# A change to a kernel

A Trainium2 kernel in Tile. Each change is traced through the code before it is run; then its result is given, and at the end why.

## The inputs

From the reference program:

~~~python
D_MODEL = 1024
BATCH = 1
SEQ = 1024
DEPTH = 2
GRID_W = 64
CTX_LEN = 256
MIX_WIDTH = D_MODEL
F_GROUPS = 4
F_CH = MIX_WIDTH // 2 // F_GROUPS
F_WIDTH = F_GROUPS * F_CH
H_DIFF = 4
DH = MIX_WIDTH // 2 // H_DIFF // 2
DV = 2 * DH
QK_WIDTH = H_DIFF * 2 * DH
ATT_WIDTH = H_DIFF * DV
F0 = 0
Q0 = F0 + F_WIDTH
K0 = Q0 + QK_WIDTH
V0 = K0 + QK_WIDTH
G0 = V0 + ATT_WIDTH
EVEN_IN = G0 + MIX_WIDTH
CONV_WIDTH = MIX_WIDTH
CONV_K = 3
ODD_IN = 4 * CONV_WIDTH
N_EVEN = (DEPTH + 1) // 2
N_ODD = DEPTH // 2
ROPE_BASE = 10000.0
Q_BLOCK = 128
EPS = 1e-6
ATTN_SCALE = DH ** -0.5
kernel_name = "hybrid_fourier_diffattn_shortconv_dit"
_drawn_inputs = setup_inputs
def setup_inputs(seed: int = 0) -> dict:
    key = jax.random.key(seed)
    ks = jax.random.split(key, 20)
    f32 = jnp.float32
    D = D_MODEL
    nrm = lambda k, shape, s: (jax.random.normal(k, shape, f32) * s)
    return {
        "x": nrm(ks[0], (BATCH, SEQ, D), 1.0),
        "c": nrm(ks[1], (BATCH, D), 1.0),
        "ctx": nrm(ks[2], (BATCH, CTX_LEN, D), 1.0),
        "c_ctx": nrm(ks[3], (D,), 1.0),
        "norm_g": 1.0 + nrm(ks[4], (DEPTH, D), 0.02),
        "ada_w": nrm(ks[5], (DEPTH, D, 3 * D), D ** -0.5),
        "ada_b": nrm(ks[6], (DEPTH, 3 * D), 0.01),
        "even_w_in": nrm(ks[7], (N_EVEN, D, EVEN_IN), D ** -0.5),
        "even_q_norm": 1.0 + nrm(ks[8], (N_EVEN, DH), 0.02),
        "even_k_norm": 1.0 + nrm(ks[9], (N_EVEN, DH), 0.02),
        "even_lambda_q1": nrm(ks[10], (N_EVEN, DH), 0.1),
        "even_lambda_k1": nrm(ks[11], (N_EVEN, DH), 0.1),
        "even_lambda_q2": nrm(ks[12], (N_EVEN, DH), 0.1),
        "even_lambda_k2": nrm(ks[13], (N_EVEN, DH), 0.1),
        "even_subln": 1.0 + nrm(ks[14], (N_EVEN, DV), 0.02),
        "even_w_out": nrm(ks[15], (N_EVEN, MIX_WIDTH, D), MIX_WIDTH ** -0.5),
        "odd_w_in": nrm(ks[16], (N_ODD, D, ODD_IN), D ** -0.5),
        "odd_conv_w": nrm(ks[17], (N_ODD, CONV_K, CONV_WIDTH), CONV_K ** -0.5),
        "odd_w_out": nrm(ks[18], (N_ODD, CONV_WIDTH, D), CONV_WIDTH ** -0.5),
    }
def setup_inputs(seed=0):
    import zlib
    import numpy as np
    out = dict(_drawn_inputs(seed))
    spreads = {}
    factors = {'even_q_norm': 8.0,
     'even_k_norm': 8.0,
     'even_lambda_q1': 8.0,
     'even_lambda_q2': 3.592,
     'even_subln': 7.583}
    for name, (base, spread) in spreads.items():
        noise = np.random.default_rng([zlib.crc32(name.encode()), seed]).standard_normal(out[name].shape)
        drawn = base * np.exp(spread * noise) if base else spread * noise
        out[name] = __import__('jax').numpy.asarray(drawn.astype(out[name].dtype))
    for name, factor in factors.items():
        out[name] = (out[name] * factor).astype(out[name].dtype)
    return out
~~~

## The kernel

This version passes the check below. Parts that the changes do not touch are left out, as marked.

~~~python
from contextlib import ExitStack
import numpy as np
import concourse.bass as bass
import concourse.tile as tile
from concourse import mybir
F32 = mybir.dt.float32
F32R = mybir.dt.float32r
AF = mybir.ActivationFunctionType
ALU = mybir.AluOpType
AX = mybir.AxisListType
PSUM = bass.MemoryType.PSUM
ENG = mybir.EngineType
MANUAL = {ENG.PE, ENG.DVE, ENG.Activation, ENG.Pool}
P = 128
D = 1024
T = 1024
TC = 256
KT = 8
NTC = TC // P
NK = NTC + T // P
NKEY = NK * P
NH = 4
EPS = 1e-6
LAM0 = 0.2
NB = 512
POOLK = 256
S_C, S_G, S_B, S_CW, S_SUB, S_QG, S_KG, S_L = 0, 16, 32, 80, 104, 105, 169, 233
S_N = 489
def block_kernel(tc, A):
# ... lines 30 to 32 left out
    def opn(name, side="left", space=None):
        kw = dict(name=name, bufs=1, side=side, reuse_waits="tile")
        if space is not None:
            kw["space"] = space
        cm = tc.tile_pool(**kw)
        pools[name] = (cm, cm.__enter__())
        return pools[name][1]
    def cls(*names):
        for n in names:
            pools.pop(n)[0].__exit__(None, None, None)
    f32 = lambda t: t.bitcast(F32)
    const = opn("const")
    wp = opn("w")
    hp = opn("h")
    pst = opn("pst", space=PSUM)
    acc = opn("acc", space=PSUM)
# ... lines 49 to 54 left out
    sel, ident = cst[:, 0:2], cst[:, 2:2 + P]
    ones = const.tile([P, P], F32, name="ones")
    nc.vector.memset(ones, 1.0)
    mhalf = const.tile([P, 8], F32, name="mhalf")
# ... lines 59 to 61 left out
    xs = [[None] * KT for _ in range(2)]
    def load_x(half):
        for k in range(KT):
            t = hp.tile([P, NB], F32, name="xt", tag="h", bufs=33)
            nc.sync.dma_start(out=t, in_=A["xT"][k, :, half * NB:(half + 1) * NB])
            xs[half][k] = t
    cs = const.tile([P, KT, 32], F32, name="cs")
# ... lines 69 to 71 left out
    shiftc = [const.tile([P, KT, 2], F32, name=f"shift{L}") for L in range(2)]
    sc = [const.tile([P, KT, 2], F32, name=f"sc{L}") for L in range(2)]
    gate = [const.tile([P, KT], F32, name=f"gate{L}") for L in range(2)]
    bias1 = const.tile([P, 2, KT], F32, name="bias1")
    nc.vector.tensor_scalar(
        out=bias1, in0=small[:, S_B:S_B + 48].rearrange("p (l k) -> p l k", l=2)[:, :, 8:16],
        scalar1=1.0, scalar2=None, op0=ALU.add)
    def ada_load(L, j):
        ts = []
        for q in range(2):
            t = adap.tile([P, 4, NB], F32, name="ada_raw", bufs=3)
            nc.sync.dma_start(out=t, in_=A["ada"][L, j, q])
            ts.append(t)
        return ts
    def ada_mul(L, j, ts=None):
        ts = ts or ada_load(L, j)
        ps = pst.tile([P, NB], F32, name="ps_ada", tag="t", bufs=2)
        for kk in range(2):
            for i in range(4):
                k = 2 * i + kk
                nc.tensor.matmul(ps[32 * i:32 * i + 32, :], lhsT=cs[:, k, :], rhs=ts[k // 4][:, k % 4, :],
                                 start=kk == 0, stop=kk == 1)
        ev = post.tile([P, NB], F32, name="ada_ev", tag="o", bufs=3)
        nc.scalar.copy(out=ev, in_=ps)
        return ev
    def ada_col(L, j, ev):
        ps2 = pst.tile([P, 8], F32, name="ps_col", tag="t", bufs=2)
# ... lines 99 to 102 left out
        if j < 4:
            ks = slice(2 * j, 2 * j + 2)
            nc.vector.tensor_tensor(
                out=shiftc[L][:, ks, :], in0=p3[:, 0:2, :],
                in1=small[:, bb + 2 * j:bb + 2 * j + 2].unsqueeze(2).broadcast_to([P, 2, 2]), op=ALU.add)
            nc.vector.tensor_tensor(
                out=sc[L][:, ks, :], in0=p3[:, 2:4, :],
                in1=bias1[:, L, ks].unsqueeze(2).broadcast_to([P, 2, 2]), op=ALU.add)
            nc.vector.tensor_tensor(
                out=sc[L][:, ks, :], in0=sc[L][:, ks, :],
                in1=small[:, S_G + 8 * L + 2 * j:S_G + 8 * L + 2 * j + 2].unsqueeze(2).broadcast_to([P, 2, 2]),
                op=ALU.mult)
        else:
            ks = slice(4 * (j - 4), 4 * (j - 4) + 4)
# ... lines 117 to 169 stand in the diff
        hi = pool.tile([P, n], F32R, name="hhi", tag=tag, bufs=bufs)
        nc.scalar.copy(out=hi, in_=x)
        lo = pool.tile([P, n], F32R, name="hlo", tag=tag, bufs=bufs)
        eng.tensor_tensor(out=lo, in0=x, in1=f32(hi), op=ALU.subtract)
        return hi, lo
    post = opn("post", "right")
    lw = post.tile([P, 2, 64], F32, name="lw", tag="sqk", bufs=1)
    l4 = small[:, S_L:S_L + 256].rearrange("p (v d) -> p v d", v=4)
    l2 = const.tile([P, 2], F32, name="l2")
    neglam = const.tile([P, 1], F32, name="neglam")
    nc.vector.tensor_mul(out=lw, in0=l4[:, 0:4:2, :], in1=l4[:, 1:4:2, :])
    nc.vector.tensor_reduce(out=l2, in_=lw, op=ALU.add, axis=AX.X)
    nc.scalar.activation(out=l2, in_=l2, func=AF.Exp)
    nc.vector.tensor_sub(out=neglam, in0=l2[:, 1:2], in1=l2[:, 0:1])
    nc.vector.tensor_scalar(out=neglam, in0=neglam, scalar1=-LAM0, scalar2=None, op0=ALU.add)
    g08 = const.tile([P, 1], F32, name="g08")
    nc.vector.tensor_scalar(out=g08, in0=small[:, S_SUB:S_SUB + 1], scalar1=1.0 - LAM0, scalar2=None, op0=ALU.mult)
    rope = wp.tile([P, 2, KT, 64], F32, name="rope", tag="wraw", bufs=2)
    nc.sync.dma_start(out=rope, in_=A["rope"])
    gains = post.tile([P, 2, 64], F32, name="gains")
    nc.vector.tensor_scalar(out=gains[:, 0, :], in0=small[:, S_QG:S_QG + 64], scalar1=0.125, scalar2=None,
                            op0=ALU.mult)
    nc.vector.tensor_copy(out=gains[:, 1, :], in_=small[:, S_KG:S_KG + 64])
    gt = {}
    for w in range(2):
        t1 = post.tile([P, KT, 64], F32, name=f"gt1_{w}")
        nc.gpsimd.tensor_tensor(out=t1, in0=rope[:, 0], in1=gains[:, w:w + 1, :].broadcast_to([P, KT, 64]),
                                op=ALU.mult)
        t2 = post.tile([P, KT, 64], F32, name=f"gt2_{w}")
# ... lines 199 to 201 left out
        for s in range(2):
            for c in range(2):
                nc.gpsimd.tensor_tensor(out=o4[:, :, c, s, :], in0=i4[:, :, c, s, :],
                                        in1=g4[:, c, 1 - s, :].unsqueeze(1).broadcast_to([P, KT, 16]), op=ALU.mult)
        gt[w] = (t1, t2)
    kd = tc.dram_tile((2, 2 * NH, P, NK, P), F32, name="kd")
    qd = tc.dram_tile((2 * NH, P, KT, P), F32, name="qd")
    vd = tc.dram_tile((NH, P, NK, P), F32, name="vd")
    def proj_step(ps, tt, c, k):
        if tt < NTC:
            hh, hl = (a[:, tt * P:(tt + 1) * P] for a in HC[k])
        else:
            half, o = divmod(tt - NTC, 4)
            hh, hl = (a[:, o * P:(o + 1) * P] for a in H[half][k])
        whi, wlo = (w[:, (k % 2) * NB:(k % 2 + 1) * NB] for w in W[(0, 4, 8, 20)[c] + k // 2])
        nc.tensor.matmul(ps, lhsT=hh, rhs=whi, start=k == 0, stop=False)
        nc.tensor.matmul(ps, lhsT=hh, rhs=wlo, start=False, stop=False)
        nc.tensor.matmul(ps, lhsT=hl, rhs=whi, start=False, stop=k == KT - 1)
    def proj_tok(tt, c):
        ps = acc.tile([P, NB], F32, name="ps_tok", tag="acc", bufs=6)
        for k in range(KT):
            proj_step(ps, tt, c, k)
        return ps
    def qk_a(ps, w, tt):
        sq = post.tile([P, NB], F32, name="sqk", bufs=1)
        nc.scalar.activation(out=sq, in_=ps, func=AF.Square)
        s8 = post.tile([P, 8], F32, name="s8", bufs=2)
        nc.vector.tensor_reduce(out=s8, in_=sq.rearrange("p (a d) -> p a d", d=64), op=ALU.add, axis=AX.X)
        nc.gpsimd.tensor_scalar(out=s8, in0=s8, scalar1=1.0 / 64, scalar2=EPS, op0=ALU.mult, op1=ALU.add)
        nc.gpsimd.tensor_tensor(out=s8, in0=s8, in1=mhalf, op=ALU.pow)
        kn = post.tile([P, NB], F32, name="kn", bufs=2)
        k3 = kn.rearrange("p (a d) -> p a d", d=64)
        nc.vector.tensor_tensor(out=k3, in0=ps.rearrange("p (a d) -> p a d", d=64),
                                in1=s8.unsqueeze(2).broadcast_to([P, 8, 64]), op=ALU.mult)
        ctx_ = w == 1 and tt < NTC
        if not ctx_:
            t = tt - NTC
            t1, t2 = gt[w]
            o = post.tile([P, NB], F32, name="ko", tag="o", bufs=3)
            o5 = o.rearrange("p (a c s j) -> p a c s j", a=8, c=2, s=2)
            k5 = kn.rearrange("p (a c s j) -> p a c s j", a=8, c=2, s=2)
            g2 = t2[:, t, :].rearrange("p (c s j) -> p c s j", c=2, s=2)
            for s in range(2):
                nc.vector.tensor_tensor(out=o5[:, :, :, s, :], in0=k5[:, :, :, 1 - s, :],
                                        in1=g2[:, :, s, :].unsqueeze(1).broadcast_to([P, 8, 2, 16]), op=ALU.mult)
            nc.vector.tensor_tensor(out=k3, in0=k3, in1=t1[:, t:t + 1, :].broadcast_to([P, 8, 64]), op=ALU.mult)
        ods = []
        for b in range(2):
            od = post.tile([P, 4, 2, 64], F32, name="od", bufs=4)
            kb = k3[:, 4 * b:4 * b + 4, :]
            if ctx_:
                nc.vector.tensor_tensor(out=od[:, :, 0, :], in0=kb, op=ALU.mult,
                                        in1=gains[:, 1:2, :].broadcast_to([P, 4, 64]))
# ... lines 255 to 257 left out
            nc.scalar.copy(out=od[:, :, 1, :], in_=od[:, :, 0, :])
            ods.append(od)
        return ods, w, tt
    def qk_b(ods, w, tt):
        for b, od in enumerate(ods):
            pt = pst.tile([P, NB], F32, name="ps_t", tag="t", bufs=2)
            for a in range(4):
                nc.tensor.transpose(pt[:, a * P:(a + 1) * P], od[:, a].rearrange("p r d -> p (r d)"), ident)
            th = post.tile([P, NB], F32R, name="th", tag="th", bufs=2)
            nc.scalar.copy(out=th, in_=pt)
            ab = slice(4 * b, 4 * b + 4)
            v = lambda t: t.rearrange("p (a d) -> p a d", a=4)
            if w == 1:
                tl = post.tile([P, NB], F32R, name="tl", tag="tl", bufs=2)
                nc.vector.tensor_sub(out=tl, in0=pt, in1=f32(th))
                nc.sync.dma_start(out=kd[0, ab, :, tt, :].rearrange("a p d -> p a d"), in_=v(f32(th)))
                nc.sync.dma_start(out=kd[1, ab, :, tt, :].rearrange("a p d -> p a d"), in_=v(f32(tl)))
            else:
                nc.vector.tensor_sub(out=th[64:128, :], in0=pt[64:128, :], in1=f32(th[64:128, :]))
# ... lines 277 to 306 stand in the diff
    first = list(range(6))
    accs = [acc.tile([P, NB], F32, name="ps_tok", tag="acc", bufs=6) for _ in first]
    fins = []
    def mod0(j):
        for k in (2 * j, 2 * j + 1):
            HC[k] = modulated(xc[k], TC, 0, k, 1, hcp, "hc", 17)
        for k in (2 * j, 2 * j + 1):
            H[0][k] = modulated(xs[0][k], NB, 0, k, 0, hp, "h", 33)
    def steps(j, tiles):
# ... lines 316 to 343 stand in the diff
    for k in range(KT):
        H[1][k] = modulated(xs[1][k], NB, 0, k, 0, hp, "h", 33, nc.vector if k % 2 else nc.gpsimd)
    adas = [(0, 4), (0, 5)] + [(1, j) for j in range(6)]
    evs = []
    alds = [ada_load(*adas[0])]
    def ada_some():
        if evs:
            ada_col(*evs.pop())
        if adas:
            L, j = adas.pop(0)
# ... lines 354 to 361 stand in the diff
    for tt in range(len(first), NK):
        fins.append(qk_a(proj_tok(tt, 0), 1, tt))
        qk_b(*fins.pop(0))
    wnext(2)
# ... lines 366 to 371 stand in the diff
        nc.sync.dma_start(out=vd[:, :, tt, :].rearrange("h p d -> p h d"),
# ... lines 373 to 389 stand in the diff
        ps = acc.tile([P, NB], F32, name="ps_feat", tag="acc", bufs=6)
        whi, wlo = w
        for k in range(KT):
            a, b = whi[:, k * P:(k + 1) * P], wlo[:, k * P:(k + 1) * P]
            nc.tensor.matmul(ps, lhsT=a, rhs=rhs[half][k][0], start=k == 0, stop=False)
            nc.tensor.matmul(ps, lhsT=a, rhs=rhs[half][k][1], start=False, stop=False)
            nc.tensor.matmul(ps, lhsT=b, rhs=rhs[half][k][0], start=False, stop=k == KT - 1)
        return ps
    def gate_tile(f, pool, bufs=2):
        w = W[12 + f]
        for half in range(2):
            ps = proj_feat(w, H, half)
            s = pool.tile([P, NB], F32, name="sg_o", tag="o", bufs=bufs)
            nc.scalar.activation(out=s, in_=ps, func=AF.Silu)
            nc.sync.dma_start(out=sgd[f, :, half * NB:(half + 1) * NB], in_=s)
            if fins:
                qk_b(*fins.pop(0))
            if evs:
                ada_some()
    gate_tile(0, post, 3)
    cls("post", "hc", "ada")
    fod = tc.dram_tile((4, P, T), F32, name="fod")
    ftab = opn("ftab", "right")
    tabs = ftab.tile([P, 4, 4, NB], F32R, name="tabs")
    for i in range(4):
        nc.gpsimd.dma_start(out=tabs[:, i], in_=A["dft"][i])
    ftx = ftab.tile([P, NB + 2], F32R, name="ftx")
    nc.gpsimd.dma_start(out=ftx, in_=A["dftx"])
    zodd, alt = ftx[:, 0:NB], ftx[:, NB:NB + 2]
    cht = ftab.tile([P, 4, P], F32R, name="cht")
    nc.gpsimd.dma_start(out=cht, in_=A["dftc"])
    ge = opn("ge", "right")
    for f in range(1, KT):
        wnext()
        gate_tile(f, ge)
    wnext(4)
    EO = [ftab.tile([P, 4, NB], F32R, name=f"eo{i}") for i in range(4)]
    for n in range(4):
        psa = proj_tok(NTC + n, 3)
        a = ge.tile([P, NB], F32, name="fa", bufs=2)
        nc.scalar.copy(out=a, in_=psa)
        psb = proj_tok(NTC + n + 4, 3)
        for i, op in enumerate((ALU.add, ALU.subtract)):
            e = ge.tile([P, NB], F32, name=f"fe{i}", bufs=1)
            nc.vector.tensor_tensor(out=e, in0=a, in1=psb, op=op)
            nc.scalar.copy(out=EO[2 * i][:, n, :], in_=e)
# ... lines 436 to 442 stand in the diff
        hi = pool.tile([P, n], F32R, name=name + "h", bufs=bufs)
        nc.scalar.copy(out=hi, in_=src)
        lo = pool.tile([P, n], F32R, name=name + "l", bufs=bufs)
        nc.vector.tensor_sub(out=lo, in0=src, in1=f32(hi))
        return hi, lo
    def fft_a(g):
        cs_ = slice(g * P, (g + 1) * P)
        sg = fev.tile([P, T], F32, name="sgf", bufs=1)
        nc.sync.dma_start(out=sg, in_=sgd[g])
        pc = acc.tile([P, NB], F32, name="ps_gc", tag="acc", bufs=6)
        ps = acc.tile([P, NB], F32, name="ps_gs", tag="acc", bufs=6)
        p5 = pst.tile([P, 8], F32, name="ps_g5", tag="t", bufs=2)
        for i, (pp, th, tl) in enumerate(((pc, 0, 1), (ps, 2, 3))):
            for n in range(4):
                xh, xl = EO[2 * i][:, n, cs_], EO[2 * i + 1][:, n, cs_]
                nc.tensor.matmul(pp, lhsT=xh, rhs=tabs[:, th, n], start=n == 0, stop=False)
                nc.tensor.matmul(pp, lhsT=xh, rhs=tabs[:, tl, n], start=False, stop=False)
                nc.tensor.matmul(pp, lhsT=xl, rhs=tabs[:, th, n], start=False, stop=i == 1 and n == 3)
# ... lines 461 to 463 left out
            if i == 0:
                nc.tensor.matmul(pp, lhsT=EO[2][:, 0, cs_], rhs=zodd, start=False, stop=False)
                nc.tensor.matmul(pp, lhsT=EO[3][:, 0, cs_], rhs=zodd, start=False, stop=True)
        ch, cl = split(fev, pc, NB, "gc", 2)
        sh, sl = split(fev, ps, NB, "gs", 2)
        dh, dl = split(fev, p5[:, 0:2], 2, "g5", 2)
        return g, sg, ch, cl, sh, sl, dh, dl
    def fft_b(g, sg, ch, cl, sh, sl, dh, dl):
        pe = acc.tile([P, NB], F32, name="ps_fe", tag="acc", bufs=6)
        po = acc.tile([P, NB], F32, name="ps_fo", tag="acc", bufs=6)
        p6 = pst.tile([P, 8], F32, name="ps_f5", tag="t", bufs=2)
        for pp, a, b, i, n in ((pe, ch, cl, 0, NB), (po, sh, sl, 2, NB), (p6, dh, dl, 0, 2)):
            nc.tensor.matmul(pp[:, :n], lhsT=cht[:, i], rhs=a, start=True, stop=False)
            nc.tensor.matmul(pp[:, :n], lhsT=cht[:, i + 1], rhs=a, start=False, stop=False)
            nc.tensor.matmul(pp[:, :n], lhsT=cht[:, i], rhs=b, start=False, stop=True)
        e = fev.tile([P, NB], F32, name="fee", bufs=1)
        nc.scalar.copy(out=e, in_=pe)
        fo = fev.tile([P, T], F32, name="fo", bufs=2)
        nc.vector.tensor_sub(out=fo[:, 0:NB], in0=e, in1=po)
        nc.vector.tensor_add(out=fo[:, NB:T], in0=e, in1=po)
        nc.vector.tensor_copy(out=fo[:, NB:NB + 1], in_=p6[:, 0:1])
        nc.vector.tensor_mul(out=fo, in0=fo, in1=sg)
        nc.sync.dma_start(out=fod[g], in_=fo)
    prev = None
    for g in range(5):
        cur = fft_a(g) if g < 4 else None
        if prev is not None:
            fft_b(*prev)
        prev = cur
    man.__exit__(None, None, None)
# ... lines 494 to 499 stand in the diff
    S = [sco.tile([P, 3 * NB], F32, name=f"S{m}") for m in range(2)]
    NG = 2 * NH
    NQ = 4 * NG
    preps, tiles, z0s, groups = {}, {}, {}, {}
    def att_prep(h):
        v = ap_.tile([P, NKEY], F32, name="v", bufs=2)
        ks, qs = [], []
        for m in range(2):
            a = 2 * h + m
            qq = ap_.tile([P, T], F32R, name="qq", bufs=4)
            nc.gpsimd.dma_start(out=qq, in_=qd[a].rearrange("p t d -> p (t d)"))
            kk = [ap_.tile([P, NKEY], F32R, name=n, bufs=4) for n in ("kh", "kl")]
            for i in range(2):
                nc.gpsimd.dma_start(out=kk[i], in_=kd[i, a].rearrange("p t d -> p (t d)"))
            ks.append(kk)
            qs.append(qq)
        nc.sync.dma_start(out=v, in_=vd[h].rearrange("p t d -> p (t d)"))
        preps[h] = (ks, qs, v)
    def score(i, m):
        ks, qs, _ = preps[i // 8]
        q = qs[m][:, (i % 8) * P:(i % 8 + 1) * P]
        for c0, cn in CH:
            kc = slice(c0, c0 + cn)
            nc.tensor.matmul(S[m][:, kc], lhsT=q, rhs=ks[m][0][:, kc], start=True, stop=False)
            nc.tensor.matmul(S[m][:, kc], lhsT=q, rhs=ks[m][1][:, kc], start=False, stop=True)
    def rowmax(i, m):
        nm = av.tile([P, 1], F32, name=f"nm{m}", bufs=2)
# ... lines 527 to 533 stand in the diff
            z = z0s[i // 4][:, i % 4:i % 4 + 1]
        else:
            z = av.tile([P, 1], F32, name="z1", bufs=2)
        nc.scalar.activation(out=p, in_=S[m][:, :NKEY], func=AF.Exp, bias=tiles.pop((i, m, "nm")), accum_out=z)
        tiles[i, m] = (p, z)
    def combine(i):
        p0, z0 = tiles[i, 0]
        p1, z1 = tiles.pop((i, 1))
        c = av.tile([P, 1], F32, name="cc", bufs=2)
        nc.vector.reciprocal(out=c, in_=z1)
        nc.vector.scalar_tensor_tensor(out=c, in0=c, scalar=neglam, in1=z0, op0=ALU.mult, op1=ALU.mult)
        ks = slice(NKEY - POOLK, NKEY)
        if POOLK:
            nc.gpsimd.tensor_tensor(out=p1[:, ks], in0=p1[:, ks], in1=c.broadcast_to([P, POOLK]), op=ALU.mult)
            nc.gpsimd.tensor_tensor(out=p0[:, ks], in0=p0[:, ks], in1=p1[:, ks], op=ALU.add)
        ks = slice(0, NKEY - POOLK)
# ... lines 550 to 556 stand in the diff
        nc.scalar.copy(out=at, in_=pt)
        groups[g, k] = at
    def unit_a(g, k):
        if k == 0:
            groups[g] = pst.tile([P, NB], F32, name="ps_av", tag="t", bufs=2)
        v = preps[g // 2][2]
        nc.tensor.matmul(groups[g], lhsT=v[:, k * P:(k + 1) * P], rhs=groups.pop((g, k)),
                         start=k == 0, stop=k == NK - 1)
    def units(g, what):
        if 0 <= g < NG:
            for w in what.split():
                (unit_t if w[0] == "t" else unit_a)(g, int(w[1:]))
    def fin_a(g):
        f, half = NH + g // 2, g % 2
# ... lines 571 to 579 stand in the diff
        nc.gpsimd.tensor_scalar(out=zz, in0=zz, scalar1=EPS, scalar2=None, op0=ALU.mult)
        groups[g, "f"] = [sg, o, sq, zz]
    def fin_b(g):
        sg, o, sq, zz = groups[g, "f"]
        ps = pst.tile([P, 8], F32, name="ps_ss", tag="t", bufs=2)[:, 0:4]
        for t in range(4):
            nc.tensor.matmul(ps[:, t:t + 1], lhsT=sq[:, t * P:(t + 1) * P], rhs=ones_dv, start=True, stop=True)
        nc.vector.tensor_tensor(out=zz, in0=ps, in1=zz, op=ALU.add)
        nc.gpsimd.tensor_tensor(out=zz, in0=zz, in1=mhalf[:, 0:4], op=ALU.pow)
        dg = av.tile([P, NB], F32, name="odg", bufs=2)
        nc.gpsimd.tensor_tensor(out=dg.rearrange("p (t q) -> p t q", t=4),
                                in0=ident.unsqueeze(1).broadcast_to([P, 4, P]),
                                in1=zz.unsqueeze(2).broadcast_to([P, 4, P]), op=ALU.mult)
        groups[g, "f"].append(dg)
    def fin_c(g):
        dg = groups[g, "f"][4]
        psr = pst.tile([P, NB], F32, name="ps_r", tag="t", bufs=2)
        nc.tensor.matmul(psr, lhsT=ones, rhs=dg, start=True, stop=True)
        groups[g, "f"].append(psr)
    def fin_d(g):
        f, half = NH + g // 2, g % 2
        sg, o, _, _, _, psr = groups.pop((g, "f"))
        nc.vector.scalar_tensor_tensor(out=o, in0=o, scalar=g08, in1=psr, op0=ALU.mult, op1=ALU.mult)
        nc.gpsimd.tensor_tensor(out=o, in0=o, in1=sg, op=ALU.mult)
        yh = yao.tile([P, NB], F32R, name="yh", tag="y", bufs=16)
        nc.scalar.copy(out=yh, in_=o)
        yl = yao.tile([P, NB], F32R, name="yl", tag="y", bufs=16)
        nc.gpsimd.tensor_tensor(out=yl, in0=o, in1=f32(yh), op=ALU.subtract)
# ... lines 608 to 616 stand in the diff
                att_prep(i // 8 + 1)
            if r == 1 and 0 <= g - 2 < NG:
                fin_b(g - 2)
            if on:
                score(i, 0)
            if 0 < i <= NQ:
                expo(i - 1, 1)
            units(g - 1 if r else g - 2, U1[r])
            if r == 0 and 0 <= g - 2 < NG:
                fin_a(g - 2)
            if on:
                rowmax(i, 0)
            if 0 < i <= NQ:
                combine(i - 1)
            if on:
                expo(i, 0)
# ... lines 633 to 702 stand in the diff
            elif i == 1:
                nc.vector.tensor_mul(out=u[:, hs], in0=u[:, hs], in1=ps)
            elif i == 2:
                nc.scalar.activation(out=s[:, hs], in_=ps, func=AF.Silu)
            else:
                nc.vector.tensor_mul(out=b[:, hs], in0=s[:, hs], in1=ps)
        v = cp.tile([P, T], F32, name="v", bufs=1)
        cw = [small[:, S_CW + 3 * ct + i:S_CW + 3 * ct + i + 1] for i in range(3)]
        nc.vector.tensor_scalar(out=v, in0=u, scalar1=cw[1], scalar2=None, op0=ALU.mult)
        for i, pairs in ((0, ((1, 0, 512), (513, 514, 510), (1023, 512, 1))),
                         (2, ((0, 1, 512), (514, 513, 510), (512, 1023, 1)))):
            for d, q, n in pairs:
                nc.vector.scalar_tensor_tensor(out=v[:, d:d + n], in0=u[:, q:q + n], scalar=cw[i],
                                               in1=v[:, d:d + n], op0=ALU.mult, op1=ALU.add)
        for half in range(2):
            nc.vector.tensor_mul(out=v[:, hsl[half]], in0=v[:, hsl[half]], in1=b[:, hsl[half]])
            yh = y1p.tile([P, NB], F32R, name="yh", tag="y", bufs=32)
            nc.scalar.copy(out=yh, in_=v[:, hsl[half]])
            yl = y1p.tile([P, NB], F32R, name="yl", tag="y", bufs=32)
# ... lines 722 to 737 stand in the diff
    b = a.view(np.uint32)
    r = (b + 0x7FF + ((b >> 12) & 1)) & np.uint32(0xFFFFF000)
    return r.astype(np.uint32).view(np.float32)
def _split(a):
    h = _hi(a)
    return h, _hi((a - h).astype(np.float32))
def _constants():
    f = np.float32
    sel = np.zeros((P, 2), f)
    for i in range(4):
# ... lines 748 to 758 left out
    C, S = np.cos(ang), np.sin(ang)
    C[0] = (np.arange(512) % 2 == 0)
    t = []
    for a in (C, S):
        for q in _split(a):
            t.append(q.reshape(4, P, 512).transpose(1, 0, 2))
# ... lines 765 to 773 left out
def _layout(i):
    x = {k: np.asarray(v) for k, v in i.items()}
    d = {}
    d["xT"] = x["x"][0][_PERM].T.reshape(8, P, T)
    d["ctxT"] = x["ctx"][0].T.reshape(8, P, TC)
    col = lambda v: v.reshape(-1, P).T
    rep = lambda v: np.broadcast_to(v.reshape(1, -1), (P, v.size))
    cc = np.stack([x["c"][0], x["c_ctx"]], 1).reshape(8, P, 2).transpose(1, 0, 2).reshape(P, 16)
    cw = x["odd_conv_w"][0].T.reshape(8, P, 3).transpose(1, 0, 2).reshape(P, 24)
# ... lines 783 to 792 left out
    d["wtok"] = np.stack([wi[:, c:c + 512].reshape(4, 2, P, 512).transpose(0, 2, 1, 3).reshape(4, P, 1024)
# ... lines 794 to 801 left out
def kernel(**inputs):
# ... lines 803 to 805 left out
    arrays, A = {}, {}
    for name, a in _layout(inputs).items():
        arrays[f"in_{name}_dram"] = a
        A[name] = nc.dram_tensor(f"in_{name}_dram", a.shape, mybir.dt.from_np(a.dtype), kind="ExternalInput").ap()
    A["out"] = nc.dram_tensor("out_0_dram", (KT, P, T), F32, kind="ExternalOutput").ap()
# ... lines 811 to 817 left out
~~~

## The check

Each version is built for the chip and then run in the instruction-level simulator with its race detector on. The run must end, and the outputs must be finite and agree with the reference within bounds. A version can fail by a data race, a semaphore race, a deadlock, NaN or inf, wrong values, a read of memory that it has not written, or a refusal by the build. The simulator fills memory that was never written with NaN and refuses most reads of bytes that still belong to an earlier tile. Tile gives a tile its slot at its first write; tiles of one tag take their slots in the order in which the code first writes them, while other ready work may be reordered; a deadlock over slots is found when the kernel is built.

## Change 1, to the kernel above

~~~diff
--- before.py
+++ after.py
@@ -117,53 +117,58 @@
             nc.vector.tensor_tensor(
                 out=gate[L][:, ks], in0=p3[:, :, 0],
                 in1=small[:, bb + 16 + 4 * (j - 4):bb + 16 + 4 * (j - 4) + 4], op=ALU.add)
-    wpools = [[wp, 6, 2]]
-    wq, wdone = [], []
-    def wraw(src, n=P * KT):
-        pool, nhi, nraw = wpools[0]
-        wpools.append(wpools.pop(0))
-        raw = pool.tile([P, n], F32, name="wraw", bufs=nraw)
-        nc.sync.dma_start(out=raw, in_=src)
-        wq.append((raw, pool, nhi, n))
-    def wsplit(eng=nc.gpsimd):
-        raw, pool, nhi, n = wq.pop(0)
-        hi = pool.tile([P, n], F32R, name="whi", bufs=nhi)
-        nc.scalar.copy(out=hi, in_=raw)
-        lo = pool.tile([P, n], F32R, name="wlo", bufs=nhi)
-        eng.tensor_tensor(out=lo, in0=raw, in1=f32(hi), op=ALU.subtract)
-        return hi, lo
-    def wload(src, eng=nc.gpsimd):
-        wraw(src)
-        return wsplit(eng)
-    def rms_bcast(pool, acc_sq, n, width, name):
-        nt = n // P
-        ps = pst.tile([P, 8], F32, name="ps_ss", tag="t", bufs=2)
-        for t in range(nt):
-            nc.tensor.matmul(ps[:, t:t + 1], lhsT=acc_sq[:, t * P:(t + 1) * P], rhs=ones[:, 0:1],
-                             start=True, stop=True)
-        rs = pool.tile([P, 8], F32, name="rs", bufs=2)
-        nc.vector.tensor_scalar(out=rs[:, :nt], in0=ps[:, :nt], scalar1=1.0 / width, scalar2=EPS,
-                                op0=ALU.mult, op1=ALU.add)
-        nc.gpsimd.tensor_tensor(out=rs[:, :nt], in0=rs[:, :nt], in1=mhalf[:, :nt], op=ALU.pow)
-        dg = pool.tile([P, NB], F32, name="dg", tag="sqk", bufs=1)
-        for t in range(nt):
-            nc.vector.tensor_scalar(out=dg[:, t * P:(t + 1) * P], in0=ident, scalar1=rs[:, t:t + 1], scalar2=None,
-                                    op0=ALU.mult)
-        psr = pst.tile([P, NB], F32, name="ps_r", tag="t", bufs=2)
-        nc.tensor.matmul(psr[:, :n], lhsT=ones, rhs=dg[:, :n], start=True, stop=True)
-        r = pool.tile([P, NB], F32, name=name, tag="tl", bufs=2)
-        nc.scalar.copy(out=r[:, :n], in_=psr[:, :n])
-        return r
-    def sumsq(pool, tiles, n, eng=nc.vector):
+    wpools = [[wp, 6]]
+    wq, W, wsrc = [], [], []
+    def wraw():
+        if wsrc:
+            raw = wp.tile([P, P * KT], F32, name="wraw", bufs=2)
+            nc.sync.dma_start(out=raw, in_=wsrc.pop(0))
+            wq.append(raw)
+    def wnext(n=1, eng=nc.gpsimd):
+        for _ in range(n):
+            if not wq:
+                return
+            raw = wq.pop(0)
+            pool, nhi = wpools[0]
+            wpools.append(wpools.pop(0))
+            hi = pool.tile([P, P * KT], F32R, name="whi", bufs=nhi)
+            nc.scalar.copy(out=hi, in_=raw)
+            lo = pool.tile([P, P * KT], F32R, name="wlo", bufs=nhi)
+            eng.tensor_tensor(out=lo, in0=raw, in1=f32(hi), op=ALU.subtract)
+            W.append((hi, lo))
+            wraw()
+    def rms_sum(tiles, n, pool):
         a = pool.tile([P, NB], F32, name="ssq", tag="th", bufs=2)
         for k, t in enumerate(tiles):
             if k == 0:
                 nc.scalar.activation(out=a[:, :n], in_=t, func=AF.Square)
             else:
-                s = post.tile([P, NB], F32, name="sq", tag="o", bufs=3)
-                nc.scalar.activation(out=s[:, :n], in_=t, func=AF.Square)
-                eng.tensor_tensor(out=a[:, :n], in0=a[:, :n], in1=s[:, :n], op=ALU.add)
-        return a
+                sq = pool.tile([P, NB], F32, name="sq", tag="o", bufs=3)
+                nc.scalar.activation(out=sq[:, :n], in_=t, func=AF.Square)
+                nc.vector.tensor_add(out=a[:, :n], in0=a[:, :n], in1=sq[:, :n])
+        return token_sums(a, n)
+    def token_sums(a, n):
+        ps = pst.tile([P, 8], F32, name="ps_ss", tag="t", bufs=2)
+        for i in range(n // P):
+            nc.tensor.matmul(ps[:, i:i + 1], lhsT=a[:, i * P:(i + 1) * P], rhs=ones[:, 0:1], start=True, stop=True)
+        return ps
+    def rms_diag(ps, n, pool, tag):
+        nt = n // P
+        rs = const.tile([P, 4], F32, name="rs", bufs=2)
+        nc.vector.tensor_scalar(out=rs[:, :nt], in0=ps[:, :nt], scalar1=1.0 / D, scalar2=EPS,
+                                op0=ALU.mult, op1=ALU.add)
+        nc.gpsimd.tensor_tensor(out=rs[:, :nt], in0=rs[:, :nt], in1=mhalf[:, :nt], op=ALU.pow)
+        dg = pool.tile([P, NB], F32, name="dg", tag=tag[0], bufs=tag[1])
+        nc.vector.tensor_tensor(out=dg[:, :n].rearrange("p (t q) -> p t q", t=nt),
+                                in0=ident.unsqueeze(1).broadcast_to([P, nt, P]),
+                                in1=rs[:, :nt].unsqueeze(2).broadcast_to([P, nt, P]), op=ALU.mult)
+        return dg
+    def rms_rows(dg, n, pool, tag):
+        psr = pst.tile([P, NB], F32, name="ps_r", tag="t", bufs=2)
+        nc.tensor.matmul(psr[:, :n], lhsT=ones, rhs=dg[:, :n], start=True, stop=True)
+        r = pool.tile([P, NB], F32, name="r", tag=tag[0], bufs=tag[1])
+        nc.scalar.copy(out=r[:, :n], in_=psr[:, :n])
+        return r
     def modulated(x, n, L, k, col, pool, tag, bufs, eng=nc.vector):
         nc.scalar.activation(out=x, in_=x, func=AF.Identity, scale=sc[L][:, k, col:col + 1],
                              bias=shiftc[L][:, k, col:col + 1])
@@ -277,30 +282,23 @@
                 nc.sync.dma_start(out=qd[ab, :, tt - NTC, :].rearrange("a p d -> p a d"), in_=v(f32(th)))
     man = tc.manual_schedule(engines={ENG.PE})
     man.__enter__()
-    wsrc = [A["wtok"][c, q] for c in range(3) for q in range(4)] + [A["wg"][f] for f in range(KT)] \
+    wsrc += [A["wtok"][c, q] for c in range(3) for q in range(4)] + [A["wg"][f] for f in range(KT)] \
         + [A["wtok"][3, q] for q in range(4)]
-    W = []
-    def wnext(n=1):
-        for _ in range(n):
-            if wq:
-                W.append(wsplit())
-            if wsrc:
-                wraw(wsrc.pop(0))
     HC = [None] * KT
     H = [[None] * KT for _ in range(2)]
-    def normed(tiles, n, eng=nc.vector):
-        r = rms_bcast(post, sumsq(post, tiles, n, eng), n, D, "r")
+    def normed(tiles, n):
+        r = rms_rows(rms_diag(rms_sum(tiles, n, post), n, post, ("sqk", 1)), n, post, ("tl", 2))
         for t in tiles:
-            eng.tensor_tensor(out=t, in0=t, in1=r[:, :n], op=ALU.mult)
+            nc.vector.tensor_tensor(out=t, in0=t, in1=r[:, :n], op=ALU.mult)
     xc = []
     for k in range(KT):
         t = hcp.tile([P, TC], F32, name="xc", tag="hc", bufs=17)
         nc.sync.dma_start(out=t, in_=A["ctxT"][k])
         xc.append(t)
-    wraw(wsrc.pop(0))
+    wraw()
     load_x(0)
     araw = {0: ada_load(0, 0)}
-    wraw(wsrc.pop(0))
+    wraw()
     araw[1] = ada_load(0, 1)
     normed(xc, TC)
     normed(xs[0], NB)
@@ -316,28 +314,26 @@
         for i in tiles:
             for k in (2 * j, 2 * j + 1):
                 proj_step(accs[i], first[i], 0, k)
-    W.append(wsplit())
+    wnext()
     ev = ada_mul(0, 0, araw[0])
     ada_col(0, 0, ev)
     mod0(0)
-    wraw(wsrc.pop(0))
-    W.append(wsplit())
+    wnext()
     for j in range(4):
         steps(j, (0, 1))
         if j < 3:
             ev = ada_mul(0, j + 1, araw[j + 1])
         if j == 0:
+            load_x(1)
             araw[2] = ada_load(0, 2)
-            load_x(1)
         if j == 1:
-            wraw(wsrc.pop(0))
             araw[3] = ada_load(0, 3)
         steps(j, (2, 3))
         if j < 3:
             ada_col(0, j + 1, ev)
             mod0(j + 1)
         if j in (0, 1):
-            W.append(wsplit())
+            wnext()
         if j == 2:
             normed(xs[1], NB)
         steps(j, (4, 5))
@@ -354,8 +350,6 @@
             evs.append((L, j, ada_mul(L, j, alds.pop())))
             if adas:
                 alds.append(ada_load(*adas[0]))
-    for _ in range(2):
-        wraw(wsrc.pop(0))
     wnext(2)
     for i, tt in enumerate(first):
         fins.append(qk_a(accs[i], 1, tt))
@@ -366,6 +360,8 @@
     for tt in range(NK):
         if tt == 1:
             wnext(2)
+        if tt % 2 == 1:
+            ada_some()
         ps = proj_tok(tt, 1)
         v = post.tile([P, NB], F32, name="vo", tag="o", bufs=3)
         nc.scalar.copy(out=v, in_=ps)
@@ -373,17 +369,15 @@
                           in_=v.rearrange("p (h d) -> p h d", h=NH))
         if fins:
             qk_b(*fins.pop(0))
-        if tt % 2 == 1:
-            ada_some()
     wnext(2)
     for tt in range(NTC, NK):
         if tt == NTC + 1:
             wnext(2)
+        if tt % 2 == 1:
+            ada_some()
         fins.append(qk_a(proj_tok(tt, 2), 0, tt))
         if len(fins) > 2:
             qk_b(*fins.pop(0))
-        if tt % 2 == 1:
-            ada_some()
     wnext(3)
     sgd = tc.dram_tile((KT, P, T), F32, name="sgd")
     def proj_feat(w, rhs, half):
@@ -436,7 +430,12 @@
             nc.vector.tensor_sub(out=EO[2 * i + 1][:, n, :], in0=e, in1=f32(EO[2 * i][:, n, :]))
     cls("h", "w")
     wp = opn("w")
-    wpools[:] = [[wp, 2, 2]]
+    wpools[:] = [[wp, 2]]
+    del W[:]
+    wsrc += [A["wo0"][f] for _ in range(2) for f in range(KT)] \
+        + [A["wodd"][ct, i] for ct in range(KT) for i in (1, 2, 3, 0)] + [A["wo1"][f] for f in range(KT)]
+    wraw()
+    wraw()
     ap_ = opn("at")
     fev = opn("fev", "right")
     def split(pool, src, n, name, bufs=1):
@@ -494,6 +493,7 @@
     cls("acc", "fev", "ge", "ftab")
     sco = opn("sco", space=PSUM)
     yao = opn("yao", "right")
+    pp = opn("pp", "right")
     av = opn("av", "right")
     Yh, Yl = [[None] * KT for _ in range(2)], [[None] * KT for _ in range(2)]
     CH = ((0, 512), (512, 512), (1024, 256))
@@ -527,7 +527,7 @@
         nc.vector.tensor_reduce(out=nm, in_=S[m][:, :NKEY], op=ALU.max, axis=AX.X, negate=True)
         tiles[i, m, "nm"] = nm
     def expo(i, m):
-        p = av.tile([P, NKEY], F32, name=f"p{m}", bufs=(8, 2)[m])
+        p = (pp, av)[m].tile([P, NKEY], F32, name=f"p{m}", bufs=(8, 2)[m])
         if m == 0:
             if i % 4 == 0:
                 z0s[i // 4] = av.tile([P, 4], F32, name="z0", bufs=3)
@@ -550,7 +550,10 @@
         nc.vector.scalar_tensor_tensor(out=p0[:, ks], in0=p1[:, ks], scalar=c, in1=p0[:, ks], op0=ALU.mult,
                                        op1=ALU.add)
     def unit_t(g, k):
-        pt = pst.tile([P, NB], F32, name="ps_t", tag="t", bufs=2)
+        if g == NG - 1:
+            pt = S[k % 2][:, (k // 2 % 3) * NB:(k // 2 % 3 + 1) * NB]
+        else:
+            pt = pst.tile([P, NB], F32, name="ps_t", tag="t", bufs=2)
         for i in range(4):
             nc.tensor.transpose(pt[:, i * P:(i + 1) * P], tiles[4 * g + i, 0][0][:, k * P:(k + 1) * P], ident)
         at = av.tile([P, NB], F32, name="aT", bufs=3)
@@ -571,9 +574,10 @@
         sg = av.tile([P, NB], F32, name="sga", bufs=2)
         nc.sync.dma_start(out=sg, in_=sgd[f, :, half * NB:(half + 1) * NB])
         o = av.tile([P, NB], F32, name="o", bufs=2)
-        nc.scalar.copy(out=o, in_=groups.pop(g))
+        pav = groups.pop(g)
+        nc.scalar.copy(out=o, in_=pav)
         sq = av.tile([P, NB], F32, name="osq", bufs=1)
-        nc.gpsimd.tensor_tensor(out=sq, in0=o, in1=o, op=ALU.mult)
+        nc.scalar.activation(out=sq, in_=pav, func=AF.Square)
         zz = av.tile([P, 4], F32, name="zz", bufs=2)
         z0 = z0s.pop(g)
         nc.gpsimd.tensor_tensor(out=zz, in0=z0, in1=z0, op=ALU.mult)
@@ -608,9 +612,16 @@
         Yh[half][f], Yl[half][f] = yh, yl
     U1 = ("a7 t9 a8 a9", "t1 a0", "a2 t4", "t6 a5")
     U2 = ("t0", "t2 a1 t3", "a3 t5 a4", "t7 a6 t8")
+    def fo_split(src, tiles4):
+        for j, (half, g) in enumerate(tiles4):
+            yh, yl = (t[:, (j % 2) * NB:(j % 2 + 1) * NB] for t in tiles4[half, g])
+            nc.scalar.copy(out=yh, in_=src[half, g])
+            nc.gpsimd.tensor_tensor(out=yl, in0=src[half, g], in1=f32(yh), op=ALU.subtract)
+            Yh[half][g], Yl[half][g] = yh, yl
     with tc.manual_schedule(engines=MANUAL):
         att_prep(0)
-        for i in range(NQ + 6):
+        wnext(2)
+        for i in range(NQ + 5):
             g, r = divmod(i, 4)
             on = i < NQ
             if i % 8 == 1 and i // 8 + 1 < NH:
@@ -633,70 +644,115 @@
             if on:
                 score(i, 1)
                 rowmax(i, 1)
-            if r == 0 and 0 <= g - 3 < NG:
+            if i == NQ:
+                src, ys = {}, {}
+                for g2 in (0, 2):
+                    st = av.tile([P, NKEY], F32, name="src", tag="p1", bufs=2)
+                    yt = [pp.tile([P, NKEY], F32R, name="yfo", tag="p0", bufs=8) for _ in range(2)]
+                    for j in range(2):
+                        src[0, g2 + j] = st[:, j * NB:(j + 1) * NB]
+                        ys[0, g2 + j] = yt
+                        nc.sync.dma_start(out=src[0, g2 + j], in_=fod[g2 + j, :, 0:NB])
+            if r == 0 and 0 <= g - 3 < NG - 2:
                 fin_c(g - 3)
                 fin_d(g - 3)
             units(g - 1, U2[r])
-        fin_c(NG - 1)
-        fin_d(NG - 1)
-    cls("sco", "at", "av")
+            if i == NQ + 1:
+                fin_c(NG - 2)
+                fin_d(NG - 2)
+            if i == NQ + 2:
+                fo_split(src, ys)
+    cls("sco")
+    man = tc.manual_schedule(engines={ENG.PE})
+    man.__enter__()
     acc = opn("acc", space=PSUM)
-    yfo = opn("yfo", "right")
-    for g in range(4):
-        for half in range(2):
-            src = yfo.tile([P, NB], F32, name="src", bufs=4)
-            nc.sync.dma_start(out=src, in_=fod[g, :, half * NB:(half + 1) * NB])
-            yh = yfo.tile([P, NB], F32R, name="yh", tag="y", bufs=16)
-            nc.scalar.copy(out=yh, in_=src)
-            yl = yfo.tile([P, NB], F32R, name="yl", tag="y", bufs=16)
-            nc.vector.tensor_sub(out=yl, in0=src, in1=f32(yh))
-            Yh[half][g], Yl[half][g] = yh, yl
-    hp = opn("h")
-    mp = opn("m", "right")
-    Y = [[(Yh[half][k], Yl[half][k]) for k in range(KT)] for half in range(2)]
+    Y = [[None] * KT for _ in range(2)]
     x1d = tc.dram_tile((KT, P, T), F32, name="x1d")
     x1 = [[None] * KT for _ in range(2)]
-    ssq = [mp.tile([P, NB], F32, name=f"x1ss{half}") for half in range(2)]
-    for half in range(2):
-        hs = slice(half * NB, (half + 1) * NB)
-        for f in range(KT):
-            w = wload(A["wo0"][f])
-            xr = mp.tile([P, NB], F32, name="xr", bufs=2)
-            nc.sync.dma_start(out=xr, in_=A["xT"][f, :, hs])
-            ps = proj_feat(w, Y, half)
-            t = hp.tile([P, NB], F32, name="x1", tag="h", bufs=33)
-            nc.vector.scalar_tensor_tensor(out=t, in0=ps, scalar=gate[0][:, f:f + 1], in1=xr, op0=ALU.mult,
-                                           op1=ALU.add)
-            x1[half][f] = t
-            nc.sync.dma_start(out=x1d[f, :, hs], in_=t)
-            if f == 0:
-                nc.scalar.activation(out=ssq[half], in_=t, func=AF.Square)
-            else:
-                s = mp.tile([P, NB], F32, name="x1sq", bufs=2)
-                nc.scalar.activation(out=s, in_=t, func=AF.Square)
-                nc.vector.tensor_add(out=ssq[half], in0=ssq[half], in1=s)
     H1 = [[None] * KT for _ in range(2)]
-    for half in range(2):
-        r = rms_bcast(mp, ssq[half], NB, D, "r")
+    ps0 = {}
+    hsl = [slice(0, NB), slice(NB, T)]
+    def out0(half, f, ps):
+        xr = mp.tile([P, NB], F32, name="xr", bufs=2)
+        nc.sync.dma_start(out=xr, in_=A["xT"][f, :, hsl[half]])
+        t = hp.tile([P, NB], F32, name="x1", tag="h", bufs=33)
+        nc.vector.scalar_tensor_tensor(out=t, in0=ps, scalar=gate[0][:, f:f + 1], in1=xr, op0=ALU.mult,
+                                       op1=ALU.add)
+        x1[half][f] = t
+        nc.sync.dma_start(out=x1d[f, :, hsl[half]], in_=t)
+        if f == 0:
+            nc.scalar.activation(out=ssq[half], in_=t, func=AF.Square)
+        else:
+            s = mp.tile([P, NB], F32, name="x1sq", bufs=1)
+            nc.scalar.activation(out=s, in_=t, func=AF.Square)
+            nc.gpsimd.tensor_tensor(out=ssq[half], in0=ssq[half], in1=s, op=ALU.add)
+    def stats1(half):
+        ps = token_sums(ssq[half], NB)
+        return rms_diag(ps, NB, mp, ("xr", 2))
+    def mod1(half, dg):
+        r = rms_rows(dg, NB, mp, ("r", 1))
         for k in range(KT):
             nc.vector.tensor_mul(out=x1[half][k], in0=x1[half][k], in1=r)
             H1[half][k] = modulated(x1[half][k], NB, 1, k, 0, hp, "h", 33)
-    cls("m", "yfo", "yao")
+    ybuf = [(Yh[0][k], Yl[0][k]) for k in range(KT)]
+    def y0(half, ks):
+        for k in ks:
+            Y[half][k] = (Yh[half][k], Yl[half][k])
+    y0(0, range(KT))
+    pend = [proj_feat(W[0], Y, 0), proj_feat(W[1], Y, 0)]
+    fin_b(NG - 1)
+    wnext()
+    pend.append(proj_feat(W[2], Y, 0))
+    fin_c(NG - 1)
+    fin_d(NG - 1)
+    cls("at", "av")
+    yfo = opn("yfo", "right")
+    mp = opn("m")
+    hp = opn("h")
+    ssq = [mp.tile([P, NB], F32, name=f"x1ss{half}") for half in range(2)]
+    src, ys = {}, {}
+    for g2 in (0, 2):
+        st = yfo.tile([P, T], F32, name="src", bufs=2)
+        yt = [yfo.tile([P, T], F32R, name="yfo", bufs=4) for _ in range(2)]
+        for j in range(2):
+            src[1, g2 + j] = st[:, j * NB:(j + 1) * NB]
+            ys[1, g2 + j] = yt
+            nc.sync.dma_start(out=src[1, g2 + j], in_=fod[g2 + j, :, NB:T])
+    fo_split(src, ys)
+    for half in range(2):
+        y0(half, range(KT))
+        for f in range(KT):
+            if half == 0 or f < KT - 1:
+                wnext()
+            if pend:
+                ps = pend.pop(0)
+            else:
+                ps = proj_feat(W[half * KT + f], Y, half)
+            out0(half, f, ps)
+            if half == 1 and f == 0:
+                dg = stats1(0)
+            if half == 1 and f == 1:
+                mod1(0, dg)
+    cls("yfo", "pp", "yao")
     w2 = opn("w2")
-    wpools.append([w2, 2, 1])
+    wpools[:] = [[w2, 2], [w2, 2], [wp, 2], [wp, 2]]
     y1p = opn("y1", "right")
     cp = opn("cv", "right")
     Y1 = [[None] * KT for _ in range(2)]
-    hsl = [slice(0, NB), slice(NB, T)]
     for ct in range(KT):
-        ws = [wload(A["wodd"][ct, i]) for i in (1, 2, 3, 0)]
         u = cp.tile([P, T], F32, name="u", bufs=1)
         s = cp.tile([P, T], F32, name="s", bufs=1)
         b = cp.tile([P, T], F32, name="b", bufs=1)
         order = [(i, half) for half in range(2) for i in range(4)] if ct == 0 else \
                 [(i, half) for i in range(4) for half in range(2)]
         for i, half in order:
-            ps = proj_feat(ws[i], H1, half)
+            if ct == 0 and half == 1 and i == 0:
+                mod1(1, dg)
+            if half == 0:
+                wnext(eng=nc.vector)
+            ps = proj_feat(W[16 + 4 * ct + i], H1, half)
+            if ct == 0 and half == 0 and i == 1:
+                dg = stats1(1)
             hs = hsl[half]
             if i == 0:
                 nc.scalar.copy(out=u[:, hs], in_=ps)
@@ -722,16 +778,18 @@
             nc.vector.tensor_sub(out=yl, in0=v[:, hsl[half]], in1=f32(yh))
             Y1[half][ct] = (yh, yl)
     for f in range(KT):
-        w = wload(A["wo1"][f])
+        w = W[48 + f]
+        wnext(eng=nc.vector)
         for half in range(2):
-            xr = cp.tile([P, NB], F32, name="xr1", bufs=2)
+            xr = mp.tile([P, NB], F32, name="xr", bufs=2)
             nc.sync.dma_start(out=xr, in_=x1d[f, :, hsl[half]])
             ps = proj_feat(w, Y1, half)
             o = cp.tile([P, NB], F32, name="out", bufs=2)
             nc.vector.scalar_tensor_tensor(out=o, in0=ps, scalar=gate[1][:, f:f + 1], in1=xr, op0=ALU.mult,
                                            op1=ALU.add)
             nc.sync.dma_start(out=A["out"][f, :, hsl[half]], in_=o)
-    cls("cv", "y1", "w2", "h", "w", "acc", "pst", "const")
+    man.__exit__(None, None, None)
+    cls("cv", "y1", "w2", "h", "m", "w", "acc", "pst", "const")
 _PERM = np.concatenate([np.arange(512), [512], np.arange(1023, 512, -1)])
 def _hi(a):
     a = np.ascontiguousarray(a, np.float32)
~~~

### Trace

1. Hunks in order.
   - Weight streaming: `wraw` and `wnext` feed `W`, raws come only from `wp`, and the rms helpers split into `rms_sum`, `token_sums`, `rms_diag` and `rms_rows`, with `rs` in `const`.
   - Layer 0: `wsplit` calls become `wnext`, `load_x(1)` goes before `ada_load(0, 2)`, and `ada_some` goes before the projections.
   - After the Fourier inputs: `del W[:]`, 56 new sources, two raws.
   - Attention: `p0` moves to pool `pp`; `unit_t` of group 7 writes into `S`; Square reads PSUM; the loop ends at NQ+5; `src` and `yfo` reuse tags `p1` and `p0`.
   - Output 0: PE order becomes manual, three projections are pulled ahead, `fin_b/c/d(7)` move outside, `m` sits under `h`.
   - Layer 1: `wpools` alternates `w2` and `wp`, `mod1` is late, `xr` moves to `mp`.

2. Are the first 24 weights in `W` before use? Two raws precede; each `wnext` pops one and loads one. Counts: 1 before `ada_mul`, 2 before the loop, 3 at j=0, 4 at j=1, then 6, 8 after K, 10 at V tt==1, 12, 14 in Q, 17 after Q, and 24 by f=7. Step j reads `W[j]`; V reads 4..7, Q reads 8..11, gate f reads 12+f, the last projection reads 20..23. At gate f=2, `W[18]` takes the slot of `W[12]`, read at f=0. `wnext(4)` then meets `if not wq: return`. All indices exist and each of the six slots is freed by an earlier reader.

3. `ada_ev` is held over two `vo` tiles in tag "o" (3 slots). On the next `ada_some`, `ada_col(*evs.pop())` reads it before the new `ada_ev` is written. V gives 5 calls and Q gives 4: eight products and a final column. In Q, `ko` is consumed at once. No slot is held across a cycle.

4. Rms operands: `dg[:, :n]` as [128, nt, 128], `ident` and `rs` broadcast likewise, all SBUF, on DVE. `ps` from PSUM goes to DVE, not Pool. `token_sums` uses start=True on each column; the Trainium skill (PSUM page) says such a start clears bits, not data, so earlier columns survive. Legal.

5. Does `del W[:]` lose a needed weight? `proj_tok(..., 3)` is last and precedes it. `wraw` names `wp` as a closure, so it sees the reopened pool. Sources: 16 + 32 + 8 = 56, and the readers are `W[half * KT + f]` (0..15), `W[16 + 4 * ct + i]` (16..47) and `W[48 + f]` (48..55). Indices fit.

6. The tail. Group 7's `t0` runs at i=32 in U2, writing `S[0]` bank 0. `S[0]` was last read by `expo(31, 0)` at i=31; `S[1]` by `expo(31, 1)` at i=32, ahead of `t1` at i=33. Tile tracks both through tensor S. k=6 returns to `S[0]` bank 0 after k=0's copy, and k=9 lands on `S[1]` bank 1 after k=3. At i=36, `units(7, "a7 t9 a8 a9")` precedes `fin_a(7)`. `fin_b(6)` at i=33 precedes `fin_c(6)` in the same trip. Slots of "t": `ps_av(7)` holds one, and `ps_ss` then `psr` use the other in turn. No cycle there.

7. Can `yfo` in tag `p0` overwrite live probabilities? Eight slots hold tiles 24..31; `t9` of group 6 at i=32 frees 24..27. `fo_split` at i=34 needs four slots, exactly those. `src` in `p1` waits for `combine(30)` and `combine(31)`, both emitted earlier. Columns: j=0..3 with `j % 2` matches the tile built for `g2 + j`. Each 2 KiB half is written by DMA before it is read. 4 KiB fits the 5 KiB slot.

8. Is `Yh[0][7]` set before `proj_feat(W[0], Y, 0)`? f = 4 + g//2, half = g%2, so g=6 sets it in `fin_d(6)` at i=33; g=7 sets only half 1, read after `y0(1, ...)`. `fo_split` fills half 1, g=0..3 before that as well.

9. Two weight slots against lookahead three. At half 0 f=2, `wnext` makes `W[5]`, whose slot belongs to `W[3]`, read by PE only at f=3. Does this deadlock? Only PE is manual here; `W[5]`'s copy is not ready, and other ACT work may pass it. PE's projection of `W[3]` needs `W[3]`, `Y` and an accumulator, never `W[5]`. So `W[k]` waits on projection k-2, which waits on nothing later. `W[17]` at half 1 f=6 follows likewise; `if half == 0 or f < KT - 1` leaves 18 entries. `W[18]`, `W[19]` then go to `w2`; `W[20]` in `wp` waits for `W[16]`'s second half, and PE wants `W[20]` only at ct=1. The chain ends.

10. The h tag, 33 slots: x1 half 0 (8), x1[1][0..1] (2), H1[0] (16), x1[1][2..7] (6) = 32. `mod1(1)` has 1 + 8 freed = 9, takes 2 and returns 1 per k; at k=7 it has 2 left. Strict rotation would strike H1[0], but layer 0 likewise interleaves `H[0][0]` between the x tiles, and slots come from a free pool. `dg` in tag `xr` is read by `rms_rows` before its slot is wanted for good.

11. Pool order: left const, w, m, h, w2; right yao, pp, yfo, then y1, cv. Every `cls` closes from the top.

12. Space in layer 1, bytes: w 24576, m 12288 (x1ss 4096, xr 4096, x1sq 2048, r 2048), h 67584, w2 16384, y1 65536, cv 20480: 206848. Printed `const`: small 1956, selector and identity 520, ones 512, cs 1024, the rest about 650, near 4.7 KB. Sum about 211.5 KB against about 212,800. Some `const` lines are left out, so a margin near 1.3 KB rests on them. Output 0 holds 202752 plus const, lower. Attention needs about 197 KiB.

13. Forecast: no access was found without an ordering line. The riskiest new access is group 7's transposes in `S`, closed by `expo(31, 1)` being emitted before U2 and tracked by Tile. The remaining doubt is the space in step 12, then the lookahead of step 9. A pass is expected.

Verdict before the run: it passes the check (chance of passing: 80 in 100).

### Result

The version passed the check.

## Why change 1 passed

A near version deadlocked:

~~~text
DeadlockException: Deadlock detected!
Tile whi_5880 (needed by I-5881, InstTensorCopy from kernel.py::135) is waiting for a slot of tag 'whi' (without tag= or offset=, a tile's tag is its name) of pool 'w' (bufs=2); all of that tag's slots are held by whi_5754, whi_5793.
Tile wraw_5916 (needed by I-5917, InstDMACopy from kernel.py::125) is waiting for a slot of tag 'wraw' (without tag= or offset=, a tile's tag is its name) of pool 'w' (bufs=2); all of that tag's slots are held by wraw_5758, wraw_5884.
[cut]
~~~

From that version to this one:

~~~diff
--- before.py
+++ after.py
@@ -139,11 +139,17 @@
             wraw()
     def rms_sum(tiles, n, pool):
+        a = pool.tile([P, NB], F32, name="ssq", tag="th", bufs=2)
+        for k, t in enumerate(tiles):
+            if k == 0:
+                nc.scalar.activation(out=a[:, :n], in_=t, func=AF.Square)
+            else:
+                sq = pool.tile([P, NB], F32, name="sq", tag="o", bufs=3)
+                nc.scalar.activation(out=sq[:, :n], in_=t, func=AF.Square)
+                nc.vector.tensor_add(out=a[:, :n], in0=a[:, :n], in1=sq[:, :n])
+        return token_sums(a, n)
+    def token_sums(a, n):
         ps = pst.tile([P, 8], F32, name="ps_ss", tag="t", bufs=2)
-        for k, t in enumerate(tiles):
-            sq = pool.tile([P, NB], F32, name="sq", tag="o", bufs=3)
-            nc.scalar.activation(out=sq[:, :n], in_=t, func=AF.Square)
-            for i in range(n // P):
-                nc.tensor.matmul(ps[:, i:i + 1], lhsT=sq[:, i * P:(i + 1) * P], rhs=ones[:, 0:1],
-                                 start=k == 0, stop=k == len(tiles) - 1)
+        for i in range(n // P):
+            nc.tensor.matmul(ps[:, i:i + 1], lhsT=a[:, i * P:(i + 1) * P], rhs=ones[:, 0:1], start=True, stop=True)
         return ps
     def rms_diag(ps, n, pool, tag):
@@ -682,8 +688,5 @@
             nc.gpsimd.tensor_tensor(out=ssq[half], in0=ssq[half], in1=s, op=ALU.add)
     def stats1(half):
-        ps = pst.tile([P, 8], F32, name="ps_ss", tag="t", bufs=2)
-        for i in range(4):
-            nc.tensor.matmul(ps[:, i:i + 1], lhsT=ssq[half][:, i * P:(i + 1) * P], rhs=ones[:, 0:1],
-                             start=True, stop=True)
+        ps = token_sums(ssq[half], NB)
         return rms_diag(ps, NB, mp, ("xr", 2))
     def mod1(half, dg):
@@ -733,5 +736,5 @@
     cls("yfo", "pp", "yao")
     w2 = opn("w2")
-    wpools.append([w2, 2])
+    wpools[:] = [[w2, 2], [w2, 2], [wp, 2], [wp, 2]]
     y1p = opn("y1", "right")
     cp = opn("cv", "right")
~~~

The riskiest place is channel tile 0 of layer 1. There `order` runs `for half in range(2) for i in range(4)`, so `W[16]` to `W[19]` are all read for half 0 before any is read for half 1. PE's order is fixed by `tc.manual_schedule(engines={ENG.PE})`, so all four must be live together. `W[16]` and `W[17]` were already made ahead and fill both `whi` slots of `wp`.

`wpools[:] = [[w2, 2], [w2, 2], [wp, 2], [wp, 2]]` sends `W[18]` and `W[19]` to `w2`. `W[20]` and `W[21]` then take `wp` slots once the half 1 projections of `W[16]` and `W[17]` are done, and PE first reads `W[20]` at ct=1.

The near version had `wpools.append([w2, 2])`, so the list began with `wp` and `W[18]` went there. It waited for the half 1 read of `W[16]`, which stands behind the half 0 read of `W[18]` on PE. The message agrees: `whi_5880` waits in pool 'w' for `whi_5754` and `whi_5793`, likely `W[16]` and `W[17]`; the `wraw` wait is likely its backlog. The other lines that differ, in `rms_sum`, `token_sums` and `stats1`, take no slot of `whi` or `wraw`. The rule comes from code and message: a slot is freed only after its last reader. The original kernel also appended `w2`, but called `wload` four times per tile with no weight prefetched.

On a chip. No chip run of this version is shown, and a pass in the simulator leaves that open.

The trace in hindsight. The forecast was right. Step 9 decided it: "`W[18]`, `W[19]` then go to `w2`; `W[20]` in `wp` waits for `W[16]`'s second half". The recount of 18 entries, 3 + 8 + 7, holds.

Step 12 is loose in "the rest about 650": with each slot padded to 32 bytes, the remaining `const` tiles that are printed take 576 bytes, and the printed `const` is 4640. Its 206848 and 202752 recount exactly. That step rested on left-out lines, as it stated.

The pass settles the space doubt and step 10's free-slot argument for this build; the `S` reuse of step 6 held in the simulator only.

To carry over. When weight tiles are prefetched into rotating pools under a fixed PE order, list which tiles must be live together at the loop nest that reuses them last, and check that the pool rotation does not send a newer one into a slot whose last reader comes later on PE.
